# A change to a kernel

A Trainium2 kernel in raw Bass for eight cores. Each change is traced through the code before it is run; then its result is given, and at the end why.

## The inputs

From the reference program:

~~~python
D_MODEL = 1024
BATCH = 8
SEQ = 2048
DEPTH = 2
N_MIXERS = 2
GMLP_CHUNK = 128
GMLP_WIDTH = 2 * D_MODEL
GMLP_GROUPS = 8
GMLP_GROUP_DIM = GMLP_WIDTH // GMLP_GROUPS
N_HEADS = 8
HEAD_DIM = D_MODEL // N_HEADS
MOBA_BLOCK = 256
MOBA_TOPK = 3
MOBA_QCHUNK = 16
ROPE_THETA = 10000.0
D_FF = 2816
CONV_WIDTH = 3
EPS = 1e-6
NEG_INF = -1e30
N_A_LAYERS = (DEPTH + 1) // 2
N_B_LAYERS = DEPTH // 2
def setup_inputs(seed: int = 0) -> dict:
    key = jax.random.key(seed)
    ks = jax.random.split(key, 16)
    f32 = jnp.float32
    nrm = lambda k, shape, s: jax.random.normal(k, shape, f32) * s
    return {
        "x": nrm(ks[0], (BATCH, SEQ, D_MODEL), 1.0),
        "mix_norm": 1.0 + nrm(ks[1], (DEPTH, D_MODEL), 0.05),
        "a_w_in": nrm(ks[2], (N_A_LAYERS, D_MODEL, 2 * GMLP_WIDTH), D_MODEL ** -0.5),
        "a_v_gain": 1.0 + nrm(ks[3], (N_A_LAYERS, GMLP_WIDTH), 0.05),
        "a_w_s": nrm(ks[4], (N_A_LAYERS, GMLP_GROUPS, GMLP_CHUNK, GMLP_CHUNK), GMLP_CHUNK ** -0.5),
        "a_b_s": 1.0 + nrm(ks[5], (N_A_LAYERS, GMLP_GROUPS, GMLP_CHUNK), 0.1),
        "a_w_out": nrm(ks[6], (N_A_LAYERS, GMLP_WIDTH, D_MODEL), GMLP_WIDTH ** -0.5),
        "b_w_qkv": nrm(ks[7], (N_B_LAYERS, D_MODEL, 3 * D_MODEL), D_MODEL ** -0.5),
        "b_w_o": nrm(ks[8], (N_B_LAYERS, D_MODEL, D_MODEL), D_MODEL ** -0.5),
        "ffn_norm": 1.0 + nrm(ks[9], (DEPTH, D_MODEL), 0.05),
        "ffn_w_up": nrm(ks[10], (DEPTH, D_MODEL, 2 * D_FF), D_MODEL ** -0.5),
        "ffn_conv_w": nrm(ks[11], (DEPTH, CONV_WIDTH, 2 * D_FF), CONV_WIDTH ** -0.5),
        "ffn_conv_b": nrm(ks[12], (DEPTH, 2 * D_FF), 0.02),
        "ffn_w_down": nrm(ks[13], (DEPTH, D_FF, D_MODEL), D_FF ** -0.5),
        "final_norm": 1.0 + nrm(ks[14], (D_MODEL,), 0.05),
    }
~~~

## The kernel

This version passes the check below. Parts that the changes do not touch are left out, as marked.

~~~python
import numpy as np
import concourse.bass as bass
import concourse.mybir as mybir
from concourse.bass_utils import run_bass_kernel_spmd
F32 = mybir.dt.float32
BF16 = mybir.dt.bfloat16
I32 = mybir.dt.int32
AF = mybir.ActivationFunctionType
ALU = mybir.AluOpType
AX = mybir.AxisListType
D = 1024
SEQ = 2048
NB = 8
DFF = 2816
EPS = 1e-6
ROPE_THETA = 10000.0
BIG = 3.0e38
SLOTS = 4
C_GAIN = 0
C_VG = 40
C_CW = 56
C_CB = C_CW + 264
C_WS = C_CB + 88
C_BB = C_WS + 1024
C_LATE = C_CW
NCONST = C_BB + 1024
# ... lines 27 to 33 left out
    for dc in range(8):
# ... lines 35 to 48 left out
def slab_offsets():
    offs = {}
    o = 0
    for k, n in slab_defs().items():
        offs[k] = (o, n)
        o += n
    return offs, o
class Signal:
    def __init__(self, nc, name, steps, by=1):
        self.sem = nc.alloc_semaphore(name)
        self.at = {step: by * (n + 1) for n, step in enumerate(steps)}
        self.last = by * len(self.at)
NORMS = (0, 2, 1, 3, 4)
HALVES = range(2)
TILES = range(4)
CHUNKS = range(8)
HEADS = range(8)
def act_squares(g, tt, c):
    return g != 0 or tt == 0 and c % 2 == 0
SQ = [(0, tt, c) for tt in TILES for c in CHUNKS]
SQ += [(2, tt, c) for c in CHUNKS for tt in range(2)] + [(2, tt, c) for tt in (2, 3) for c in CHUNKS]
SQ += [(g, tt, c) for g in (1, 3, 4) for tt in TILES for c in CHUNKS]
SQ_SLOT = {k: n % 4 for n, k in enumerate(k for k in SQ if k[0] != 3)}
SQ_BEFORE = {k: m for m, k in zip([k for k in SQ if k[0] != 3], [k for k in SQ if k[0] != 3][4:])}
for _tt in TILES:
    for _c in CHUNKS:
        SQ_SLOT[3, _tt, _c] = _c
        if _tt:
            SQ_BEFORE[3, _tt, _c] = (3, _tt - 1, _c)
NT = [(g, tt) for g in NORMS for tt in TILES]
SUMS_BEHIND = {4: ((1, 6), (1, 7)), 5: ((0, 0), (0, 1)), 6: ((0, 2), (0, 3), (0, 4)), 7: ((0, 5),)}
def tile_by_tile(tiles):
    return [(dc, tt) for dc in range(4) for tt in tiles] + [(dc, tt) for tt in tiles for dc in range(4, 8)]
def mixed_behind(p):
    lag = 5 if p <= 6 else max(0, 5 - (p - 5) // 2)
    return p - lag
def mix_after(p):
    return range(max(0, mixed_behind(p - 1) + 1), mixed_behind(p) + 1) if p > 0 else range(max(0, mixed_behind(0) + 1))
STEPS = [(t, n) for t in TILES for n in range(2 * t + 2)]
NS = len(STEPS)
UNITS = [("k", 0), ("k", 1), ("k", 2), ("k", 3), ("q", 2), ("q", 3), ("q", 0), ("q", 1), ("v", 0), ("v", 1), ("v", 2), ("v", 3)]
AHEAD = 2
FIRST_UNITS = (8, 9, 10, 0, 1, 2, 4, 3, 5, 6, 7, 11)
OTHER_UNITS = (0, 1, 8, 2, 3, 9, 4, 5, 10, 6, 7, 11)
def units_of(h):
    return FIRST_UNITS if h == 0 else OTHER_UNITS
def ropes_of(h):
    return [u for u in units_of(h) if u < 8]
ROPE = {(h, u): 8 * h + n for h in range(8) for n, u in enumerate(ropes_of(h))}
ROPES = sorted(ROPE, key=ROPE.get)
def first_col(t, n):
    return 256 if n == 2 * t + 1 else 0
def masked_cols(t, n):
    if t < 2 or n > 2 * t:
        return None
    return (256, 512) if n == 2 * t else (0, 512)
def chunks_in(h, i):
    if h == 7:
        return []
    first = i + sum(STEPS[k][1] == 0 for k in range(i))
    return [first, first + 1] if STEPS[i][1] == 0 else [first]
OUT_IN_LAST = {4: (0, 0, 2), 5: (0, 2, 4), 6: (0, 4, 6), 7: (0, 6, 7), 8: (0, 7, 8),
               9: (1, 0, 2), 10: (1, 2, 4), 11: (1, 4, 5), 12: (1, 5, 6), 13: (1, 6, 7), 14: (1, 7, 8),
               15: (2, 0, 2), 16: (2, 2, 4), 17: (2, 4, 6), 18: (2, 6, 7), 19: (2, 7, 8)}
def extras_in(h, i):
    if h < 7:
        return []
    x = [("out", *at) for at in {1: [(6, 3)], 3: [(7, 0)], 8: [(7, 1)], 13: [(7, 2)]}.get(i, [])]
    if h == 7 and i in OUT_IN_LAST:
        tt, a, b = OUT_IN_LAST[i]
        x += [("wo", 1, tt, dc) for dc in range(a, b)]
    if h == 7 and i in (9, 15):
        x.append(("stat", 0 if i == 9 else 1))
    return x
def beside_scores(h, i):
    if i == 1:
        return [("flip", h, 0), ("flip", h, 1)]
    if h == 7:
        return []
    if i == 5:
        return ([("out", h - 1, 3, 1)] if h not in (0, 4) else []) + [("out", h, 0, 0)]
    return {11: [("out", h, 1, 0)], 19: [("gate", h + 1, 0), ("out", h, 2, 1)]}.get(i, [])
HALF_OF = {x[:3] if x[0] == "out" else x[:2]: (h * NS + i, x[-1])
           for h in range(8) for i in range(NS) for x in beside_scores(h, i)}
def extras_behind(h):
    if h % 4 != 3:
        return []
    if h == 3:
        return [("wo", 0, tt, dc) for tt in range(3) for dc in range(8)] + [("out", 3, 3)] + [("wo", 0, 3, dc) for dc in range(8)]
    last = [("wo", 1, 3, dc) for dc in range(8)]
    return [("out", 7, 3)] + last + [("stat", 2), ("stat", 3)]
# ... lines 140 to 146 left out
    bank, before, last = {}, {}, {}
# ... lines 148 to 150 left out
        bank[user], before[user], last[b] = b, last.get(b), user
    return bank, before
BANK, BEFORE = bank_users()
def turned_in_order():
    order = []
    for h in range(8):
        for i in range(NS):
            ahead = step_ahead(h, i, AHEAD)
            order += beside_scores(*ahead) if ahead else []
            order += extras_in(h, i)
        order += extras_behind(h)
    return [x[1:3] for x in order if x[0] == "out"]
def bank_done_before(h, i):
    t, n = STEPS[i]
    if n == 2 * t + 1:
        return h, t, 0
    if n == 0 and t > 0:
        return h, t - 1, 1
    if n == 0 and h > 0:
        return h - 1, 3, 1
    return None
def step_ahead(h, i, by):
    g = h * NS + i + by
    return (g // NS, g % NS) if g < 8 * NS else None
def slab_order():
    seq = []
    for half in HALVES:
# ... lines 178 to 180 left out
    def ffn(l):
        for G in range(2):
            yield from (("Wup%d_%d" % (l, G * 11 + j), 0) for j in range(11))
            yield from (("Wd%d_%d_%d" % (l, G, dc), 0) for dc in range(8 if G == 0 else 4))
# ... lines 185 to 192 left out
def build_nc():
    nc = bass.Bass("TRN2", target_bir_lowering=False)
    offs, WTOT = slab_offsets()
    xT_d = nc.dram_tensor("xT", [8, 128, SEQ], F32, kind="ExternalInput").ap()
    consts_d = nc.dram_tensor("consts", [128, NCONST], F32, kind="ExternalInput").ap()
    wts_d = nc.dram_tensor("wts", [128, WTOT], F32, kind="ExternalInput").ap()
    out_d = nc.dram_tensor("outT", [8, 128, SEQ], F32, kind="ExternalOutput").ap()
    tab_d = nc.dram_tensor("ropetab", [2, 128, SEQ], F32, kind="Internal").ap()
    mask_d = nc.dram_tensor("maskrows", [8, 8, 1024], BF16, kind="Internal").ap()
    SB_LIMIT = 227328
    sb_off = [16512]
    def alloc(name, shape, dt, at=None):
        n = 2 if dt == BF16 else 4
        for s_ in shape[1:]:
            n *= s_
        off = sb_off[0] if at is None else at
        off = (off + 63) // 64 * 64
        assert off + n <= SB_LIMIT, (name, off, n)
        t = nc.alloc_sbuf_tensor_at(name, list(shape), dt, offset=off)
        if at is None:
            sb_off[0] = off + n
        return t
    hT = alloc("hT", [128, 8, SEQ], F32)
# ... lines 216 to 219 left out
    ones = alloc("ones", [128, 128], BF16)
# ... lines 221 to 230 left out
    ARENA = sb_off[0]
# ... lines 232 to 236 left out
    t1 = alloc("t1", [128, 2, 512], F32)
# ... lines 238 to 248 left out
    R = 3
# ... lines 250 to 258 left out
    sqb = alloc("sqb", [128, 4, 512], BF16)
# ... lines 260 to 268 left out
    sqb3 = alloc("sqb3", [128, 8, 512], BF16, at=set_at)
# ... lines 270 to 280 left out
    assert sb_off[0] <= conv_at + 11264
    sb_off[0] = conv_at + 11264 + 16384
    mrep2 = alloc("mrep2", [128, 4, 512], BF16)
    mrep3.append(alloc("mrep3_1", [128, 3, 512], BF16))
    late = cst_at + 4 * C_WS
    r2 = alloc("r2", [128, 2, 512], F32, at=late)
    an = alloc("an", [128, 2, 2, 2, 128], BF16, at=late + 4096)
    mrow = alloc("mrow", [8, 1024], BF16, at=late + 6144)
    cm = alloc("cm", [128, 128], BF16, at=wsb_at)
    mrep3d = alloc("mrep3d", [128, 256], BF16, at=wsb_at + 1024)
    gm = alloc("gm", [128, 8, 8], F32, at=small_at)
    rank = alloc("rank", [128, 8, 8], F32, at=small_at + 256)
    negb = alloc("negb", [128, 8, 8], F32, at=small_at + 512)
# ... lines 294 to 296 left out
    pair = [nc.alloc_psum_tensor("pair%d" % i, [128, 2, 512], F32) for i in range(2)]
    single = [nc.alloc_psum_tensor("pb%d" % i, [128, 512], F32) for i in range(4, 8)]
# ... lines 299 to 301 left out
    O_STEP = 132
    SIX = {0: (0, 1, 2, 3, 4, 5), 1: (0, 1, 2, 3, 6, 7)}
    STAT = {0: (6, 7), 2: (6, 7), 1: (4, 5), 4: (6, 7)}
    def sig(name, steps, by=1):
        return Signal(nc, name, steps, by)
    SLABS = slab_order()
    SLAB_AT = {key: i for i, key in enumerate(SLABS)}
    w_landed = [sig("w_landed%d" % s, [i for i in range(len(SLABS)) if i % SLOTS == s], 16) for s in range(SLOTS)]
    def slab(name, turn=0):
        i = SLAB_AT[(name, turn)]
        return wslots[i % SLOTS], w_landed[i % SLOTS].sem, w_landed[i % SLOTS].at[i]
# ... lines 313 to 320 left out
    SINCOS = [(w, n) for n in range(1) for w in ("sin", "cos")] + [(w, n) for w in ("sin", "cos") for n in range(1, 6)]
    setup = sig("setup", ["ident", "ones", "eps", "msk", "half", "freq0", "sign", "wsb"])
    angle = sig("angle", SINCOS + ["signed"])
    masks_set = sig("masks_set", ["cm", "elig", "negb", "ones_v0", "ones_v1"])
    table = sig("table", ["freq", "sin", "cos"])
    sq_act = sig("sq_act", [k for k in SQ if act_squares(*k)])
    sq_dve = sig("sq_dve", [k for k in SQ if not act_squares(*k)])
    stat_mm = sig("stat_mm", SQ)
    rs_ln = sig("rs_ln", NT)
    rs_ok = sig("rs_ok", NT)
    y_dve = sig("y_dve", [(g, tt, c) for g, tt in NT for c in CHUNKS])
    VB = [(half, vb, ch) for half in HALVES for vb in range(4) for ch in CHUNKS]
    UT = [(half, fc, tt) for half in HALVES for fc in range(16) for tt in range(2)]
    WO_ORDER = [[(dc, tt) for dc in CHUNKS for tt in range(2)], tile_by_tile(range(2))]
    WO = [(half, dc, tt) for half in HALVES for dc, tt in WO_ORDER[half]]
# ... lines 336 to 340 left out
    LG = [(l, G) for l in range(2) for G in range(2)]
    UP = [(l, G, n) for l, G in LG for n in range(44)]
    DN_ORDER = [[(dc, tt) for dc in CHUNKS for tt in TILES], tile_by_tile(TILES)]
    DN = [(l, G, dc, tt) for l, G in LG for dc, tt in DN_ORDER[G]]
# ... lines 345 to 350 left out
    HU = [(h, u) for h in HEADS for u in units_of(h)]
    ST = [(h, i) for h in HEADS for i in range(NS)]
    OB = [(h, t, x) for h in HEADS for t in TILES for x in range(2)]
    OT = turned_in_order()
    WB = [(hg, tt, dc) for hg in range(2) for tt in TILES for dc in CHUNKS]
# ... lines 356 to 373 left out
    for half in HALVES:
# ... lines 375 to 379 left out
        for dc in range(8 if half == 0 else 4):
# ... lines 381 to 384 left out
        for dc in range(8 if G == 0 else 4):
# ... lines 386 to 392 left out
    def wait_h(e, g, tt, c):
        if g == 0:
            e.wait_ge(x_in[tt, c // 4].sem, x_in[tt, c // 4].last)
        elif g == 2:
            e.wait_ge(wo_add.sem, wo_add.at[tt // 2, c, tt % 2])
        elif g == 3:
            e.wait_ge(wb_add.sem, wb_add.at[1, tt, c])
        else:
            e.wait_ge(dn_add.sem, dn_add.at[0 if g == 1 else 1, 1, c, tt])
    def ts(tt):
        return slice(tt * 512, (tt + 1) * 512)
    def gain(g, c):
        return cst[:, C_GAIN + g * 8 + c:C_GAIN + g * 8 + c + 1]
    def cw(l, chunk, k):
        o = C_CW + (l * 44 + chunk) * 3 + k
        return cst[:, o:o + 1]
    def cb(l, chunk):
        o = C_CB + l * 44 + chunk
        return cst[:, o:o + 1]
    def bank_of(*user):
        return a_bank[BANK[user]]
    def beside(key, cols):
        g, half = HALF_OF[key]
        return pair[g % 2][:, half, 0:cols]
    def out_place(h, t):
        if ("out", h, t) in BANK:
            return bank_of("out", h, t)[:, 0:256].bitcast(BF16)
        return beside(("out", h, t), 256).bitcast(BF16)
    def gate_place(h):
        return bank_of("gate", h)[:, 0:64] if h == 0 else beside(("gate", h), 64)
    def flip_place(h, half):
        return pair[(h * NS + 1) % 2][0:8, half, 0:256].bitcast(BF16)
    scale = float(128 ** -0.5)
    def pe_sums(e, g, tt, cs):
        bank = bank_of("stat", tt)[:, :] if g == 3 else pb[STAT[g][tt % 2]]
        for c in cs:
            if c == 0 and g == 3:
                pe_take(e, "stat", tt)
            elif c == 0 and tt >= 2:
                e.wait_ge(rs_ln.sem, rs_ln.at[g, tt - 2])
            if act_squares(g, tt, c):
                e.wait_ge(sq_act.sem, sq_act.at[g, tt, c])
            else:
                e.wait_ge(sq_dve.sem, sq_dve.at[g, tt, c])
            if (g, tt, c) == (0, 0, 0):
                e.wait_ge(setup.sem, setup.at["ones"])
            e.matmul(bank, lhsT=ones[:, :], rhs=(sqb3 if g == 3 else sqb)[:, SQ_SLOT[g, tt, c], :], start=c == 0,
                     stop=c == 7).then_inc(stat_mm.sem, 1)
    def pe_wait_y(e, g, tt, c):
        e.wait_ge(y_dve.sem, y_dve.at[g, tt, c])
    def pe_gmlp_v(e, half):
        for vb in range(4):
            wv = []
# ... lines 446 to 472 left out
        fc, tt = p // 2, p % 2
# ... lines 474 to 485 left out
        fc, tt = q // 2, q % 2
# ... lines 487 to 499 left out
    def pe_gmlp_out(e, half):
        for m, (dc, tt) in enumerate(WO_ORDER[half]):
            if half == 1 and dc >= 4:
                wt = wxo[dc - 4]
                if tt == 0:
                    e.wait_ge(wx_landed[dc - 4].sem, wx_landed[dc - 4].at["Wo"])
            else:
                wt, landed, value = slab("Wo%d" % dc, half)
# ... lines 508 to 511 left out
                e.wait_ge(us_ok.sem, us_ok.at[half, 15, tt])
            if m >= 6:
                e.wait_ge(wo_add.sem, wo_add.at[(half, *WO_ORDER[half][m - 6])])
            for k in range(16):
                mm = e.matmul(pb[m % 6], lhsT=wo[:, k, :], rhs=uT[:, k, ts(tt)], start=k == 0, stop=k == 15)
            mm.then_inc(wo_mm.sem, 1)
            if half == 0 and dc >= 1:
                pe_sums(e, 2, tt, (dc - 1,))
            if half == 1 and dc >= 4:
                for back, c in SUMS_BEHIND[dc]:
                    if tt >= back:
                        pe_sums(e, 2, 2 + tt - back, (c,))
    def pe_gmlp(e):
        for half in HALVES:
            pe_gmlp_v(e, half)
            for p in range(32):
                pe_gmlp_u(e, half, p)
                for q in mix_after(p):
                    pe_gmlp_mix(e, half, q)
            pe_gmlp_out(e, half)
    def pe_ffn(e, l):
        g = 2 + l
        for G in range(2):
            for j in range(11):
# ... lines 536 to 538 left out
                for tt in TILES:
                    n = 4 * j + tt
                    for b, w in enumerate("gu"):
# ... lines 542 to 544 left out
                        elif G == 1:
                            e.wait_ge(dn_add.sem, dn_add.at[l, 0, 6 + bank // 4, bank % 4])
                        elif l == 0 and bank < 6:
                            e.wait_ge(wo_add.sem, wo_add.at[(1, *WO_ORDER[1][(12, 13, 14, 15, 10, 11)[bank]])])
                        for k in CHUNKS:
                            if G == 0 and j == 0 and b == 0:
# ... lines 551 to 577 left out
    def pe_take(e, *user):
        before = BEFORE[user]
        if before is None:
            last = DN_ORDER[1][28 + BANK[user]]
            e.wait_ge(dn_add.sem, dn_add.at[(0, 1, *last)])
            return
        what, at = before[0], before[1:]
        if what == "unit" and at[1] < 8:
            e.wait_ge(r1_ok.sem, r1_ok.at[at])
        elif what == "unit":
            e.wait_ge(vh_ok.sem, vh_ok.at[at])
        elif what == "gate":
            e.wait_ge(gate_out.sem, gate_out.at[at[0]])
        elif what == "out":
            e.wait_ge(at_ok.sem, at_ok.at[at])
        elif what == "stat":
            e.wait_ge(rs_ln.sem, rs_ln.at[3, at[0]])
        else:
            e.wait_ge(wb_add.sem, wb_add.at[at])
    def pe_chunk(e, h, c):
        u, half = units_of(h)[c // 2], c % 2
        kind, tt = UNITS[u]
        bank = bank_of("unit", h, u)
# ... lines 601 to 625 left out
    def pe_gate(e, h, half=None):
        if h == 0:
            pe_take(e, "gate", h)
        e.wait_ge(km_ok.sem, km_ok.at[h])
        e.wait_ge(rope_ok.sem, rope_ok.at[h, 5])
        for a in range(8):
            mm = e.matmul(gate_place(h)[:, a * 8:(a + 1) * 8], lhsT=qT[h % 2][:, (8 + a) * 128:(9 + a) * 128], rhs=kmb[:, :],
                          start=True, stop=True)
        mm.then_inc(gate_mm.sem, 1)
    def pe_flip_mask(e, h, half):
        e.wait_ge(gate.sem, gate.at[h, "nm"])
        for a in range(4 * half, 4 * half + 4):
            mm = e.transpose(flip_place(h, half)[:, (a % 4) * 128:(a % 4 + 1) * 128], nm[:, a, :], ident[:, :])
        mm.then_inc(flip_mm.sem, 1)
    def pe_turn_out(e, h, t, half=None):
        if ("out", h, t) in BANK:
            pe_take(e, "out", h, t)
        e.wait_ge(an_ok.sem, an_ok.at[h, t, 1])
        turned = out_place(h, t)
        for ql in range(4):
            mm = e.transpose(turned[:, ql * 128:(ql + 1) * 128], an[:, t % 2, ql // 2, ql % 2, :], ident[:, :])
        mm.then_inc(turn_mm.sem, 1)
    def pe_wo(e, hg, tt, dc):
        wt, landed, value = slab("Wob%d_%d" % (hg, dc // 4))
        wo = wt[:, (dc % 4) * 512:(dc % 4 + 1) * 512].rearrange("p (k c) -> p k c", k=4)
        if tt == 0 and dc % 4 == 0:
            e.wait_ge(landed, value)
        if dc == 0:
            e.wait_ge(at_ok.sem, at_ok.at[hg * 4 + 3, tt])
        pe_take(e, "wo", hg, tt, dc)
        for k in range(4):
            mm = e.matmul(bank_of("wo", hg, tt, dc)[:, :], lhsT=wo[:, k, :], rhs=attnT[:, k, ts(tt)], start=k == 0, stop=k == 3)
        mm.then_inc(wb_mm.sem, 1)
    def pe_extra(e, what, *at):
        if what == "out":
            pe_turn_out(e, *at)
        elif what == "stat":
            pe_sums(e, 3, at[0], CHUNKS)
        else:
            pe_wo(e, *at)
# ... lines 666 to 691 left out
    def pe_pv(e, h, i):
# ... lines 693 to 702 left out
        for x in range(2):
            if n == 0 and h * 4 + t > 0:
                before = h * 4 + t - 1
                e.wait_ge(an_ok.sem, an_ok.at[before // 4, before % 4, x])
            for j in range(2):
                kt = 2 * n + j
# ... lines 709 to 731 left out
                pe_pv(e, h, i)
            for extra in extras_behind(h):
                if extra != ("stat", 3):
                    pe_extra(e, *extra)
    def square_slot_free(e, g, tt, c):
        if (g, tt, c) in SQ_BEFORE:
            e.wait_ge(stat_mm.sem, stat_mm.at[SQ_BEFORE[g, tt, c]])
    def act_square(e, g, tt, c):
        wait_h(e, g, tt, c)
        square_slot_free(e, g, tt, c)
        e.activation(out=(sqb3 if g == 3 else sqb)[:, SQ_SLOT[g, tt, c], :], in_=hT[:, c, ts(tt)], func=AF.Square).then_inc(sq_act.sem, 1)
    def rs_of(g, tt):
        return (rs3 if g == 3 else rs)[:, tt % 2, :]
    def act_rsqrt(e, g, tt):
        e.wait_ge(stat_mm.sem, stat_mm.at[g, tt, 7])
        if (g, tt) == (0, 0):
            e.wait_ge(setup.sem, setup.at["eps"])
        if tt >= 2 or g in (2, 1, 4):
            main = [k for k in NT if k[0] != 3]
            done = (g, tt - 2) if g == 3 else main[main.index((g, tt)) - 2]
            e.wait_ge(y_dve.sem, y_dve.at[(*done, 7)])
        bank = bank_of("stat", tt)[:, :] if g == 3 else pb[STAT[g][tt % 2]]
        e.activation(out=rs_of(g, tt), in_=bank, func=AF.Ln, scale=1.0 / D, bias=epst[:, :]).then_inc(rs_ln.sem, 1)
        e.wait_ge(rs_ln.sem, rs_ln.at[g, tt])
        e.activation(out=rs_of(g, tt), in_=rs_of(g, tt), func=AF.Exp, scale=-0.5).then_inc(rs_ok.sem, 1)
    def act_gmlp(e):
        for c in (0, 2, 4, 6):
            act_square(e, 0, 0, c)
        act_rsqrt(e, 0, 0)
        for half in HALVES:
            e.wait_ge(ssq_zero.sem, ssq_zero.at[half])
            for vb in range(4):
                for ch in CHUNKS:
# ... lines 765 to 772 left out
                    v = vtm[:, ch, vb * 512:(vb + 1) * 512]
                    e.activation(out=v, in_=pb[(vb * 8 + ch) % 6], func=AF.Gelu_apprx_tanh).then_inc(v_gelu.sem, 1)
                    e.wait_ge(v_gelu.sem, v_gelu.at[half, vb, ch])
                    e.activation(out=junk[:, :], in_=v, func=AF.Square, accum_out=ssq[:, ch, vb:vb + 1]).then_inc(v_sq.sem, 1)
            e.wait_ge(ss_sum.sem, ss_sum.at[half])
            e.activation(out=rv[:, :], in_=ss[:, :], func=AF.Sqrt, scale=1.0 / 2048, bias=epst[:, :]).then_inc(rv_sqrt.sem, 1)
            for p in range(32):
                fc, tt = p // 2, p % 2
                e.wait_ge(u_mm.sem, u_mm.at[half, fc, tt])
                e.activation(out=uT[:, fc, ts(tt)], in_=pb[p % 4], func=AF.Gelu_apprx_tanh).then_inc(u_gelu.sem, 1)
            if half == 0:
                e.wait_ge(setup.sem, setup.at["sign"])
                e.activation(out=s_pcol[:, 2:3], in_=s_pcol[:, 2:3], func=AF.Exp, scale=-float(np.log(ROPE_THETA)) / 64.0).then_inc(table.sem, 1)
                for c in CHUNKS:
                    for tt in range(2):
                        act_square(e, 2, tt, c)
                    if c == 4:
                        act_sincos(e, "sin", s_sin)
                act_sincos(e, "cos", s_cos)
            else:
                for c in CHUNKS:
                    act_square(e, 2, 2, c)
                act_rsqrt(e, 2, 2)
                for c in CHUNKS:
                    act_square(e, 2, 3, c)
                act_rsqrt(e, 2, 3)
    def act_sincos(e, w, dst):
        e.wait_ge(angle.sem, angle.at[w, 5])
        e.activation(out=dst[:, :], in_=dst[:, :], func=AF.Sin).then_inc(table.sem, 1)
    def act_ffn(e, l):
        for G in range(2):
            for n in range(44):
                j, tt, i = n // 4, n % 4, (44 * G + n) % R
                jj, c0 = G * 11 + j, 2 + 512 * (n % 4)
                for b, w, a, t, chunk in ((0, "g", ag, tg, jj), (1, "u", au, tu, 22 + jj)):
# ... lines 808 to 811 left out
                    elif G == 1:
                        e.wait_ge(tap.sem, tap.at[l, 0, 43, w + "0"])
                    e.activation(out=a[:, c0:c0 + 512], in_=bank[:, :], func=AF.Copy).then_inc(evac.sem, 1)
                    if n >= 3:
                        e.wait_ge(act_ok.sem, act_ok.at[l, G, n - 3])
                    elif G == 1:
                        e.wait_ge(act_ok.sem, act_ok.at[l, 0, 41 + n])
                    e.activation(out=t[:, i, :], in_=bank[:, :], func=AF.Identity, scale=cw(l, chunk, 2), bias=cb(l, chunk)).then_inc(evac.sem, 1)
                if n > 0:
                    act_gate(e, l, G, n - 1)
            act_gate(e, l, G, 43)
        for tt in TILES:
            for c in CHUNKS:
                act_square(e, 1 if l == 0 else 4, tt, c)
            act_rsqrt(e, 1 if l == 0 else 4, tt)
    def act_gate(e, l, G, n):
        i = (44 * G + n) % R
        e.wait_ge(tap.sem, tap.at[l, G, n, "g0"])
        e.activation(out=tg[:, i, :], in_=tg[:, i, :], func=AF.Gelu_apprx_tanh).then_inc(gate_gelu.sem, 1)
    def act_unit(e, h, u):
        kind, tt = UNITS[u]
        if kind == "v":
            e.wait_ge(unit_mm.sem, unit_mm.at[h, u])
            e.activation(out=vh[h % 2][:, tt * 4:(tt + 1) * 4, 0:128], in_=bank_of("unit", h, u)[:, :].rearrange("p (a c) -> p a c", a=4),
                         func=AF.Copy).then_inc(vh_ok.sem, 1)
        if u == 5:
            act_key_means(e, h)
    def act_key_means(e, h):
        e.wait_ge(rope_ok.sem, rope_ok.at[h, 3])
        e.wait_ge(km_zero.sem, km_zero.at[h])
        if h > 0:
            e.wait_ge(gate_mm.sem, gate_mm.at[h - 1])
        for n in range(8):
            e.activation(out=junk_k[:, n % 2, :], in_=kT[h % 2][:, n * 256:(n + 1) * 256], func=AF.Copy, accum_out=km32[:, n:n + 1]).then_inc(km_sum.sem, 1)
            if n >= 1:
                e.wait_ge(km_sum.sem, km_sum.at[h, n - 1])
        e.wait_ge(km_sum.sem, km_sum.at[h, 7])
        e.activation(out=kmb[:, :], in_=km32[:, :], func=AF.Copy, scale=1.0 / 256).then_inc(km_ok.sem, 1)
    def act_exp(e, h, i):
        c0, g = first_col(*STEPS[i]), h * NS + i
        e.wait_ge(score_mm.sem, score_mm.at[h, i])
        if g == 0:
            e.wait_ge(masks_set.sem, masks_set.at["negb"])
        if g >= 3:
            e.wait_ge(pv_mm.sem, pv_mm.at[(g - 3) // NS, (g - 3) % NS])
        e.activation(out=pT[g % 3][:, :, c0:512], in_=pair[g % 2][:, :, c0:512], func=AF.Exp, scale=scale).then_inc(p_exp.sem, 1)
    def act_turned(e, h, t):
        e.wait_ge(turn_mm.sem, turn_mm.at[h, t])
        if h == 4:
            e.wait_ge(wb_mm.sem, wb_mm.at[0, t, 7])
        e.activation(out=attnT[:, h % 4, ts(t)], in_=out_place(h, t), func=AF.Copy).then_inc(at_ok.sem, 1)
    def act_beside(e, h, i):
        for x in beside_scores(h, i):
            if x[0] == "out":
                act_turned(e, x[1], x[2])
            elif x[0] == "gate":
                act_gate_out(e, x[1])
            else:
                e.wait_ge(flip_mm.sem, flip_mm.at[h, x[2]])
                if h > 0:
                    e.wait_ge(mask_out.sem, mask_out.at[h - 1])
                e.activation(out=mrow[:, 512 * x[2]:512 * x[2] + 512], in_=flip_place(h, x[2]), func=AF.Copy).then_inc(mrow_ok.sem, 1)
    def act_gate_out(e, h):
        e.wait_ge(gate_mm.sem, gate_mm.at[h])
        if h > 0:
            e.wait_ge(gate.sem, gate.at[h - 1, "gm"])
        e.activation(out=graw[:, :], in_=gate_place(h), func=AF.Copy).then_inc(gate_out.sem, 1)
    def act_squares_of(e, extras):
        for extra in extras:
            if extra[0] == "wo" and extra[1] == 1 and act_squares(3, extra[2], extra[3]):
                act_square(e, 3, extra[2], extra[3])
# ... lines 883 to 913 left out
    def dve_setup(e):
        e.wait_ge(iota_done.sem, iota_done.at["io_f"])
        e.tensor_single_scalar(out=ident[:, :], in_=io_f[:, 0:128], scalar=0.0, op=ALU.is_equal).then_inc(setup.sem, 1)
        e.memset(ones[:, :], 1.0).then_inc(setup.sem, 1)
        e.memset(epst[:, :], EPS).then_inc(setup.sem, 1)
        e.tensor_single_scalar(out=msk[:, :], in_=io_f[:, 0:128], scalar=0.0, op=ALU.is_ge).then_inc(setup.sem, 1)
        e.wait_ge(iota_done.sem, iota_done.at["pcol"])
        e.tensor_single_scalar(out=s_pcol[:, 1:2], in_=s_pcol[:, 0:1], scalar=64.0, op=ALU.is_ge).then_inc(setup.sem, 1)
        e.wait_ge(setup.sem, setup.at["half"])
        e.scalar_tensor_tensor(out=s_pcol[:, 2:3], in0=s_pcol[:, 1:2], scalar=-64.0, in1=s_pcol[:, 0:1], op0=ALU.mult,
                               op1=ALU.add).then_inc(setup.sem, 1)
        e.tensor_scalar(out=s_pcol[:, 3:4], in0=s_pcol[:, 1:2], scalar1=-2.0, scalar2=1.0, op0=ALU.mult, op1=ALU.add).then_inc(setup.sem, 1)
    def dve_mixing_weights(e):
        e.wait_ge(setup.sem, setup.at["msk"])
        e.wait_ge(cst_in[1].sem, cst_in[1].last)
        e.tensor_tensor(out=wsb[:, :, :], in0=cst[:, C_WS:C_WS + 1024].rearrange("p (g t) -> p g t", g=8),
                        in1=msk[:, :].unsqueeze(1).to_broadcast([128, 8, 128]), op=ALU.mult).then_inc(setup.sem, 1)
# ... lines 931 to 946 left out
        elif n in (3, 4):
# ... lines 948 to 951 left out
    def dve_sign(e):
        e.wait_ge(table.sem, table.at["sin"])
        e.tensor_scalar(out=s_sin[:, :], in0=s_sin[:, :], scalar1=s_pcol[:, 3:4], scalar2=None, op0=ALU.mult).then_inc(angle.sem, 1)
    def dve_square(e, g, tt, c):
        if act_squares(g, tt, c):
            return
        wait_h(e, g, tt, c)
        square_slot_free(e, g, tt, c)
        e.tensor_tensor(out=(sqb3 if g == 3 else sqb)[:, SQ_SLOT[g, tt, c], :], in0=hT[:, c, ts(tt)], in1=hT[:, c, ts(tt)],
                        op=ALU.mult).then_inc(sq_dve.sem, 1)
    def dve_y(e, g, tt, cs):
        for c in cs:
            e.wait_ge(rs_ok.sem, rs_ok.at[g, tt])
            if (g, tt, c) == (0, 0, 0):
                e.wait_ge(cst_in[0].sem, cst_in[0].last)
            e.scalar_tensor_tensor(out=hT[:, c, ts(tt)] if g == 4 else yT[:, c, ts(tt)], in0=hT[:, c, ts(tt)], scalar=gain(g, c),
                                   in1=rs_of(g, tt), op0=ALU.mult, op1=ALU.mult).then_inc(y_dve.sem, 1)
    def dve_mixed(e, half, q):
        fc, tt = q // 2, q % 2
# ... lines 971 to 983 left out
    def dve_gmlp(e):
        e.memset(ssq[:, :, :], 0.0).then_inc(ssq_zero.sem, 1)
        for tt in TILES:
# ... lines 987 to 991 left out
        for half in HALVES:
# ... lines 993 to 1006 left out
            for m, (dc, tt) in enumerate(WO_ORDER[half]):
                gs = ts(half * 2 + tt)
                e.wait_ge(wo_mm.sem, wo_mm.at[half, dc, tt])
                e.tensor_tensor(out=hT[:, dc, gs], in0=pb[m % 6], in1=hT[:, dc, gs], op=ALU.add).then_inc(wo_add.sem, 1)
                if half == 0 and m < 12:
                    dve_angle(e, *SINCOS[m])
# ... lines 1013 to 1016 left out
    def dve_ffn(e, l):
# ... lines 1018 to 1021 left out
        for G in range(2):
            for n in range(44):
                i, c0, jj = (44 * G + n) % R, 2 + 512 * (n % 4), G * 11 + n // 4
                for k in (1, 0):
                    for w, a, t, chunk in (("g", ag, tg, jj), ("u", au, tu, 22 + jj)):
# ... lines 1027 to 1031 left out
                        e.scalar_tensor_tensor(out=t[:, i, :], in0=a[:, lo:lo + 512], scalar=cw(l, chunk, k), in1=t[:, i, :],
                                               op0=ALU.mult, op1=ALU.add).then_inc(tap.sem, 1)
                if n > 0:
                    dve_gate(e, l, G, n - 1)
            dve_gate(e, l, G, 43)
            banks = range(8) if G == 0 else SIX[1 - l]
            for m, (dc, tt) in enumerate(DN_ORDER[G]):
                e.wait_ge(dn_mm.sem, dn_mm.at[l, G, dc, tt])
                e.tensor_tensor(out=hT[:, dc, ts(tt)], in0=pb[banks[m % len(banks)]], in1=hT[:, dc, ts(tt)], op=ALU.add).then_inc(dn_add.sem, 1)
                if G == 1 and dc == 4 and tt >= 2:
                    dve_y(e, 1 if l == 0 else 4, tt - 2, (6, 7))
# ... lines 1043 to 1047 left out
    def dve_gate(e, l, G, n):
        i = (44 * G + n) % R
        e.wait_ge(gate_gelu.sem, gate_gelu.at[l, G, n])
        e.wait_ge(tap.sem, tap.at[l, G, n, "u0"])
        e.tensor_tensor(out=actT[:, n // 4, ts(n % 4)], in0=tg[:, i, :], in1=tu[:, i, :], op=ALU.mult).then_inc(act_ok.sem, 1)
    def dve_attn_consts(e):
        e.wait_ge(iota_done.sem, iota_done.at["blk"])
        e.tensor_scalar(out=cm[:, :], in0=kf[:, 0:128], scalar1=0.0, scalar2=BIG,
                        op0=ALU.is_ge, op1=ALU.mult).then_inc(masks_set.sem, 1)
        e.tensor_single_scalar(out=elig[:, :, :], in_=kf[:, 512:576].rearrange("p (a b) -> p a b", a=8), scalar=0.0,
                               op=ALU.is_ge).then_inc(masks_set.sem, 1)
        e.wait_ge(masks_set.sem, masks_set.at["elig"])
        e.tensor_scalar(out=negb[:, :, :], in0=elig[:, :, :], scalar1=-1.0, scalar2=1e30, op0=ALU.add, op1=ALU.mult).then_inc(masks_set.sem, 1)
        for s in range(2):
            e.memset(vh[s][:, :, 128:130], 1.0).then_inc(masks_set.sem, 1)
    def dve_rope(e, h, u):
        k, cols = ROPE[h, u], ts(UNITS[u][1])
        e.wait_ge(unit_mm.sem, unit_mm.at[h, u])
        if k == 0:
            e.wait_ge(cos_in.sem, cos_in.last)
            e.wait_ge(sin_in.sem, sin_in.last)
        if k >= 2:
            e.wait_ge(rope_ok.sem, rope_ok.at[ROPES[k - 2]])
        e.tensor_tensor(out=r2[0:64, k % 2, :], in0=bank_of("unit", h, u)[64:128, :], in1=sinT[64:128, cols], op=ALU.mult).then_inc(r2_ok.sem, 1)
        e.tensor_tensor(out=r2[64:128, k % 2, :], in0=bank_of("unit", h, u)[0:64, :], in1=sinT[0:64, cols], op=ALU.mult).then_inc(r2_ok.sem, 1)
        e.tensor_tensor(out=r1[:, k % 2, :], in0=bank_of("unit", h, u)[:, :], in1=cosT[:, cols], op=ALU.mult).then_inc(r1_ok.sem, 1)
    def dve_unit(e, h, u):
        if u < 8:
            dve_rope(e, h, u)
        if u == 4:
            if h > 0:
                e.wait_ge(km_ok.sem, km_ok.at[h - 1])
            e.memset(km32[:, :], 0.0).then_inc(km_zero.sem, 1)
    def dve_gates(e, h):
# ... lines 1082 to 1084 left out
        e.tensor_tensor(out=gm[:, :, :], in0=graw[:, :].rearrange("p (a b) -> p a b", a=8), in1=negb[:, :, :],
                        op=ALU.add).then_inc(gate.sem, 1)
        e.wait_ge(gate.sem, gate.at[h, "gm"])
        for a in range(8):
# ... lines 1089 to 1113 left out
    def dve_normalize(e, h, t, x):
        last = STEPS.index((t, 2 * t + x))
        e.wait_ge(pv_mm.sem, pv_mm.at[h, last])
        tiles = o_bank[x][:, 0:2 * O_STEP].rearrange("p (a c) -> p a c", a=2)
# ... lines 1118 to 1120 left out
        if n > 1:
            e.wait_ge(turn_mm.sem, turn_mm.at[(n - 2) // 4, (n - 2) % 4])
        e.reciprocal(out=rec[:, x, :], in_=tiles[:, :, 128]).then_inc(rec_ok.sem, 1)
        e.wait_ge(rec_ok.sem, rec_ok.at[h, t, x])
        e.tensor_tensor(out=an[:, t % 2, x, :, :], in0=tiles[:, :, 0:128], in1=rec[:, x, :].unsqueeze(2).to_broadcast([128, 2, 128]),
                        op=ALU.mult).then_inc(an_ok.sem, 1)
    def dve_wo(e, hg, tt, dc):
        e.wait_ge(wb_mm.sem, wb_mm.at[hg, tt, dc])
        if hg == 1:
            e.wait_ge(wb_add.sem, wb_add.at[0, tt, dc])
        e.tensor_tensor(out=hT[:, dc, ts(tt)], in0=bank_of("wo", hg, tt, dc)[:, :], in1=hT[:, dc, ts(tt)], op=ALU.add).then_inc(wb_add.sem, 1)
    def dve_extra(e, what, *at):
        if what == "wo":
            dve_wo(e, *at)
# ... lines 1135 to 1169 left out
    def pool_program(e):
        issued = [0]
        def load_through(key, ahead=SLOTS - 1):
            while issued[0] < min(SLAB_AT[key] + 1 + ahead, len(SLABS)):
                i = issued[0]
                name = SLABS[i][0]
                o, ne = offs[name]
                if i >= SLOTS:
                    done, step = slab_done[SLABS[i - SLOTS]]
                    e.wait_ge(done.sem, done.at[step])
                e.dma_start(out=wslots[i % SLOTS][:, 0:ne], in_=wts_d[:, o:o + ne]).then_inc(w_landed[i % SLOTS].sem, 16)
                issued[0] += 1
        def load_rest(name, turn, slots, first):
            for i in range(4):
                o, ne = offs[name % (4 + i)]
                e.dma_start(out=slots[i][:, 0:ne], in_=wts_d[:, o:o + ne]).then_inc(wx_landed[i].sem, 16)
        e.iota(io_f[:, :], pattern=[[1, 256]], base=0, channel_multiplier=-1, allow_small_or_imprecise_dtypes=True).then_inc(iota_done.sem, 1)
        e.iota(s_pcol[:, 0:1], pattern=[[0, 1]], base=0, channel_multiplier=1, allow_small_or_imprecise_dtypes=True).then_inc(iota_done.sem, 1)
        e.wait_ge(x_in[0, 0].sem, x_in[0, 0].last)
        load_through(("Wv0_1", 0), 0)
        e.wait_ge(x_in[1, 0].sem, x_in[1, 0].last)
        load_through(("Wv1_1", 0), 0)
        load_through(("Wo0", 0))
        e.wait_ge(s_mm.sem, s_mm.at[0, 15, 1])
        e.iota(s_kf[:, :], pattern=[[1, SEQ]], base=0, channel_multiplier=0, allow_small_or_imprecise_dtypes=True).then_inc(iota_done.sem, 1)
        load_through(("Wo0", 1))
        e.wait_ge(s_mm.sem, s_mm.at[1, 15, 1])
        load_rest("Wo%d", "Wo", wxo, 4)
        load_through(("Wup0_0", 0))
        load_through(("Wd0_1_0", 0))
        e.wait_ge(tap.sem, tap.at[0, 1, 43, "u0"])
        load_rest("Wd0_1_%d", 0, wxd, 4)
        load_through(("Wqk0", 0))
        e.wait_ge(dn_mm.sem, dn_mm.at[0, 1, 7, 3])
        e.iota(kf[:, 0:128], pattern=[[1, 128]], base=0, channel_multiplier=-1, allow_small_or_imprecise_dtypes=True).then_inc(iota_done.sem, 1)
        e.iota(kf[:, 512:576].rearrange("p (a b) -> p a b", a=8), pattern=[[1, 8], [-2, 8]], base=6, channel_multiplier=0,
               allow_small_or_imprecise_dtypes=True).then_inc(iota_done.sem, 1)
        for h in HEADS:
            load_through(("Wqk%d" % h, 0))
            for u in ropes_of(h):
# ... lines 1210 to 1213 left out
                e.tensor_tensor(out=(qT if kind == "q" else kT)[h % 2][:, ts(tt)], in0=r1[:, k % 2, :], in1=r2[:, k % 2, :],
                                op=ALU.add).then_inc(rope_ok.sem, 1)
            load_through(("Wvh%d" % h, 0))
        load_through(("Wob1_0", 0))
        load_through(("Wup1_0", 0))
        load_through(("Wd1_1_0", 0))
        e.wait_ge(tap.sem, tap.at[1, 1, 43, "u0"])
        load_rest("Wd1_1_%d", 1, wxd, 4)
    def sp_program(e):
        def load_x(tt, hf):
            e.dma_start(out=hT[:, 4 * hf:4 * hf + 4, ts(tt)], in_=xT_d[4 * hf:4 * hf + 4, :, ts(tt)].rearrange("c p t -> p c t")
                        ).then_inc(x_in[tt, hf].sem, 16)
        def landed(name):
            wt, sem, value = slab(name, 0)
            e.wait_ge(sem, value)
        load_x(0, 0)
        load_x(0, 1)
        e.dma_start(out=cst[:, 0:C_LATE], in_=consts_d[:, 0:C_LATE]).then_inc(cst_in[0].sem, 16)
        landed("Wv0_0")
        load_x(1, 0)
        load_x(1, 1)
        landed("Wv1_0")
        e.dma_start(out=cst[:, C_LATE:], in_=consts_d[:, C_LATE:]).then_inc(cst_in[1].sem, 16)
        load_x(2, 0)
        load_x(2, 1)
        landed("Wv2_0")
        load_x(3, 0)
        load_x(3, 1)
        e.wait_ge(angle.sem, angle.at["signed"])
        e.dma_start(out=tab_d[0], in_=s_sin[:, :]).then_inc(tab_out[0].sem, 16)
        e.wait_ge(table.sem, table.at["cos"])
        e.dma_start(out=tab_d[1], in_=s_cos[:, :]).then_inc(tab_out[1].sem, 16)
        for t_ in tab_out:
            e.wait_ge(t_.sem, t_.last)
        e.wait_ge(act_ok.sem, act_ok.at[0, 1, 43])
        e.dma_start(out=sinT[:, :], in_=tab_d[0]).then_inc(sin_in.sem, 16)
        e.dma_start(out=cosT[:, :], in_=tab_d[1]).then_inc(cos_in.sem, 16)
        for h in HEADS:
            e.wait_ge(mrow_ok.sem, mrow_ok.at[h, 1])
            e.dma_start(out=mask_d[h], in_=mrow[:, :]).then_inc(mask_out.sem, 16)
            e.wait_ge(mask_out.sem, mask_out.at[h])
            if h > 0:
                e.wait_ge(p_sel.sem, p_sel.at[h - 1, STEPS.index((2, 4))])
            e.dma_start(out=mrep2[:, :, :], in_=mask_d[h][0:4, 0:512].partition_broadcast(128)).then_inc(mask_in2.sem, 16)
            e.dma_start(out=mrep2d[:, :], in_=mask_d[h][4, 256:512].partition_broadcast(128)).then_inc(mask_in2.sem, 16)
            if h > 0:
                e.wait_ge(p_sel.sem, p_sel.at[h - 1, STEPS.index((3, 6))])
            for part in range(2):
                e.dma_start(out=mrep3[part][:, :, :], in_=mask_d[h][3 * part:3 * part + 3, 512:1024].partition_broadcast(128)
                            ).then_inc(mask_in3.sem, 16)
            e.dma_start(out=mrep3d[:, :], in_=mask_d[h][6, 768:1024].partition_broadcast(128)).then_inc(mask_in3.sem, 16)
        for tt in range(3):
            e.wait_ge(y_dve.sem, y_dve.at[4, tt, 7])
            e.dma_start(out=out_d[:, :, ts(tt)].rearrange("c p t -> p c t"), in_=hT[:, :, ts(tt)]).then_inc(out_done.sem, 16)
        for c in (0, 2, 4, 6):
            e.wait_ge(y_dve.sem, y_dve.at[4, 3, c + 1])
            e.dma_start(out=out_d[c:c + 2, :, ts(3)].rearrange("c p t -> p c t"), in_=hT[:, c:c + 2, ts(3)]).then_inc(out_done.sem, 16)
        e.wait_ge(out_done.sem, out_done.last)
    with nc.Block() as block:
        @block.tensor
        def _(e):
            pe_gmlp(e)
            pe_ffn(e, 0)
            pe_attn(e)
            pe_ffn(e, 1)
            pe_sums(e, 4, 3, (6, 7))
        @block.scalar
        def _(e):
            act_gmlp(e)
            act_ffn(e, 0)
            act_attn(e)
            act_ffn(e, 1)
        @block.vector
        def _(e):
            dve_setup(e)
            dve_gmlp(e)
            dve_ffn(e, 0)
            dve_attn(e)
            dve_ffn(e, 1)
        @block.gpsimd
        def _(e):
            pool_program(e)
        @block.sync
        def _(e):
            sp_program(e)
    return nc
def _kpc(w, nk):
    C = w.shape[1]
    return np.ascontiguousarray(w.reshape(nk, 128, C).transpose(1, 0, 2))
# ... lines 1303 to 1305 left out
    def put(name, arr):
        o, n = offs[name]
        wts[:, o:o + n] = arr.reshape(128, n)
# ... lines 1309 to 1316 left out
    for dc in range(8):
# ... lines 1318 to 1373 left out
~~~

## The check

Each version is built for the chip and then run in the instruction-level simulator with its race detector on. The run must end, and the outputs must be finite and agree with the reference within bounds. A version can fail by a data race, a semaphore race, a deadlock, NaN or inf, wrong values, a read of memory that it has not written, or a refusal by the build. The simulator fills memory that was never written with NaN and refuses most reads of bytes that still belong to an earlier tile.

## Change 1, to the kernel above

~~~diff
--- before.py
+++ after.py
@@ -66,17 +66,26 @@
 def act_squares(g, tt, c):
     return g != 0 or tt == 0 and c % 2 == 0
 SQ = [(0, tt, c) for tt in TILES for c in CHUNKS]
-SQ += [(2, tt, c) for c in CHUNKS for tt in range(2)] + [(2, tt, c) for tt in (2, 3) for c in CHUNKS]
-SQ += [(g, tt, c) for g in (1, 3, 4) for tt in TILES for c in CHUNKS]
-SQ_SLOT = {k: n % 4 for n, k in enumerate(k for k in SQ if k[0] != 3)}
-SQ_BEFORE = {k: m for m, k in zip([k for k in SQ if k[0] != 3], [k for k in SQ if k[0] != 3][4:])}
+SQ += [(2, tt, c) for c in CHUNKS for tt in range(2)]
+for _g, _tiles in ((2, (2, 3)), (1, TILES), (3, TILES), (4, TILES)):
+    _first = 0 if _g == 3 else 4
+    SQ += [(_g, tt, c) for c in range(_first) for tt in _tiles] + [(_g, tt, c) for tt in _tiles for c in range(_first, 8)]
+ADDED = [(g, tt, c) for g, tt, c in SQ if g in (1, 2, 4) and 0 < c < 6]
+SUMMED = [(g, tt, c) for g, tt, c in SQ if g in (0, 3) or c > 4]
+RING = [(g, tt, c) for g, tt, c in SQ if g == 0 or g != 3 and c > 0]
+SQ_SLOT = {k: n % 4 for n, k in enumerate(RING)}
+SQ_BEFORE = dict(zip(RING[4:], RING))
 for _tt in TILES:
     for _c in CHUNKS:
         SQ_SLOT[3, _tt, _c] = _c
         if _tt:
             SQ_BEFORE[3, _tt, _c] = (3, _tt - 1, _c)
+STAT_ORDER = [(0, tt, c) for tt in TILES for c in CHUNKS]
+STAT_ORDER += [(2, 0, 5), (2, 0, 6), (2, 1, 5), (2, 1, 6), (2, 0, 7), (2, 1, 7)]
+STAT_ORDER += [(g, tt, c) for g, tt, c in SUMMED if (g, tt) in ((2, 2), (2, 3)) or g == 1]
+STAT_ORDER += [k for k in SUMMED if k[0] == 3] + [k for k in SUMMED if k[0] == 4]
 NT = [(g, tt) for g in NORMS for tt in TILES]
-SUMS_BEHIND = {4: ((1, 6), (1, 7)), 5: ((0, 0), (0, 1)), 6: ((0, 2), (0, 3), (0, 4)), 7: ((0, 5),)}
+SUMS_BEHIND = {4: ((1, 6), (1, 7)), 5: (), 6: (), 7: ((0, 5),)}
 def tile_by_tile(tiles):
     return [(dc, tt) for dc in range(4) for tt in tiles] + [(dc, tt) for tt in tiles for dc in range(4, 8)]
 def mixed_behind(p):
@@ -284,6 +293,7 @@
     mrep3.append(alloc("mrep3_1", [128, 3, 512], BF16))
     late = cst_at + 4 * C_WS
     r2 = alloc("r2", [128, 2, 512], F32, at=late)
+    acc = alloc("acc", [128, 4, 512], F32, at=late)
     an = alloc("an", [128, 2, 2, 2, 128], BF16, at=late + 4096)
     mrow = alloc("mrow", [8, 1024], BF16, at=late + 6144)
     cm = alloc("cm", [128, 128], BF16, at=wsb_at)
@@ -325,7 +335,8 @@
     table = sig("table", ["freq", "sin", "cos"])
     sq_act = sig("sq_act", [k for k in SQ if act_squares(*k)])
     sq_dve = sig("sq_dve", [k for k in SQ if not act_squares(*k)])
-    stat_mm = sig("stat_mm", SQ)
+    stat_mm = sig("stat_mm", STAT_ORDER)
+    sq_added = sig("sq_added", ADDED)
     rs_ln = sig("rs_ln", NT)
     rs_ok = sig("rs_ok", NT)
     y_dve = sig("y_dve", [(g, tt, c) for g, tt in NT for c in CHUNKS])
@@ -399,6 +410,8 @@
             e.wait_ge(wb_add.sem, wb_add.at[1, tt, c])
         else:
             e.wait_ge(dn_add.sem, dn_add.at[0 if g == 1 else 1, 1, c, tt])
+    def total(g, tt):
+        return t1[:, tt % 2, :] if g == 2 else acc[:, tt, :]
     def ts(tt):
         return slice(tt * 512, (tt + 1) * 512)
     def gain(g, c):
@@ -426,17 +439,20 @@
     def pe_sums(e, g, tt, cs):
         bank = bank_of("stat", tt)[:, :] if g == 3 else pb[STAT[g][tt % 2]]
         for c in cs:
-            if c == 0 and g == 3:
+            first = c == (0 if g in (0, 3) else 5)
+            if first and g == 3:
                 pe_take(e, "stat", tt)
-            elif c == 0 and tt >= 2:
+            elif first and tt >= 2:
                 e.wait_ge(rs_ln.sem, rs_ln.at[g, tt - 2])
-            if act_squares(g, tt, c):
+            if (g, tt, c) in ADDED:
+                e.wait_ge(sq_added.sem, sq_added.at[g, tt, c])
+            elif act_squares(g, tt, c):
                 e.wait_ge(sq_act.sem, sq_act.at[g, tt, c])
             else:
                 e.wait_ge(sq_dve.sem, sq_dve.at[g, tt, c])
             if (g, tt, c) == (0, 0, 0):
                 e.wait_ge(setup.sem, setup.at["ones"])
-            e.matmul(bank, lhsT=ones[:, :], rhs=(sqb3 if g == 3 else sqb)[:, SQ_SLOT[g, tt, c], :], start=c == 0,
+            e.matmul(bank, lhsT=ones[:, :], rhs=(sqb3 if g == 3 else sqb)[:, SQ_SLOT[g, tt, c], :], start=first,
                      stop=c == 7).then_inc(stat_mm.sem, 1)
     def pe_wait_y(e, g, tt, c):
         e.wait_ge(y_dve.sem, y_dve.at[g, tt, c])
@@ -515,8 +531,8 @@
             for k in range(16):
                 mm = e.matmul(pb[m % 6], lhsT=wo[:, k, :], rhs=uT[:, k, ts(tt)], start=k == 0, stop=k == 15)
             mm.then_inc(wo_mm.sem, 1)
-            if half == 0 and dc >= 1:
-                pe_sums(e, 2, tt, (dc - 1,))
+            if half == 0 and dc == 7:
+                pe_sums(e, 2, tt, (5, 6))
             if half == 1 and dc >= 4:
                 for back, c in SUMS_BEHIND[dc]:
                     if tt >= back:
@@ -735,9 +751,18 @@
                     pe_extra(e, *extra)
     def square_slot_free(e, g, tt, c):
         if (g, tt, c) in SQ_BEFORE:
-            e.wait_ge(stat_mm.sem, stat_mm.at[SQ_BEFORE[g, tt, c]])
+            before = SQ_BEFORE[g, tt, c]
+            if before in ADDED and before[2] < 5:
+                e.wait_ge(sq_added.sem, sq_added.at[before])
+            else:
+                e.wait_ge(stat_mm.sem, stat_mm.at[before])
     def act_square(e, g, tt, c):
         wait_h(e, g, tt, c)
+        if g in (1, 2, 4) and c == 0:
+            if g == 2 and tt >= 2:
+                e.wait_ge(sq_added.sem, sq_added.at[2, tt - 2, 5])
+            e.activation(out=total(g, tt), in_=hT[:, c, ts(tt)], func=AF.Square).then_inc(sq_act.sem, 1)
+            return
         square_slot_free(e, g, tt, c)
         e.activation(out=(sqb3 if g == 3 else sqb)[:, SQ_SLOT[g, tt, c], :], in_=hT[:, c, ts(tt)], func=AF.Square).then_inc(sq_act.sem, 1)
     def rs_of(g, tt):
@@ -790,12 +815,7 @@
                         act_sincos(e, "sin", s_sin)
                 act_sincos(e, "cos", s_cos)
             else:
-                for c in CHUNKS:
-                    act_square(e, 2, 2, c)
-                act_rsqrt(e, 2, 2)
-                for c in CHUNKS:
-                    act_square(e, 2, 3, c)
-                act_rsqrt(e, 2, 3)
+                act_squares_by_tile(e, 2, (2, 3))
     def act_sincos(e, w, dst):
         e.wait_ge(angle.sem, angle.at[w, 5])
         e.activation(out=dst[:, :], in_=dst[:, :], func=AF.Sin).then_inc(table.sem, 1)
@@ -820,10 +840,15 @@
                 if n > 0:
                     act_gate(e, l, G, n - 1)
             act_gate(e, l, G, 43)
-        for tt in TILES:
-            for c in CHUNKS:
-                act_square(e, 1 if l == 0 else 4, tt, c)
-            act_rsqrt(e, 1 if l == 0 else 4, tt)
+        act_squares_by_tile(e, 1 if l == 0 else 4, TILES)
+    def act_squares_by_tile(e, g, tiles):
+        for c in range(4):
+            for tt in tiles:
+                act_square(e, g, tt, c)
+        for tt in tiles:
+            for c in range(4, 8):
+                act_square(e, g, tt, c)
+            act_rsqrt(e, g, tt)
     def act_gate(e, l, G, n):
         i = (44 * G + n) % R
         e.wait_ge(tap.sem, tap.at[l, G, n, "g0"])
@@ -1064,6 +1089,7 @@
         k, cols = ROPE[h, u], ts(UNITS[u][1])
         e.wait_ge(unit_mm.sem, unit_mm.at[h, u])
         if k == 0:
+            e.wait_ge(sq_added.sem, sq_added.at[1, 3, 5])
             e.wait_ge(cos_in.sem, cos_in.last)
             e.wait_ge(sin_in.sem, sin_in.last)
         if k >= 2:
@@ -1183,6 +1209,19 @@
             for i in range(4):
                 o, ne = offs[name % (4 + i)]
                 e.dma_start(out=slots[i][:, 0:ne], in_=wts_d[:, o:o + ne]).then_inc(wx_landed[i].sem, 16)
+        def add_square(g, tt, c):
+            e.wait_ge(sq_act.sem, sq_act.at[g, tt, c])
+            if (g, tt, c) != ADDED[0]:
+                e.wait_ge(sq_added.sem, sq_added.at[g, tt, c] - 1)
+            square = sqb[:, SQ_SLOT[g, tt, c], :]
+            e.tensor_tensor(out=square if c == 5 else total(g, tt), in0=total(g, tt), in1=square, op=ALU.add).then_inc(sq_added.sem, 1)
+        def add_squares(g, tiles):
+            for c in (1, 2, 3):
+                for tt in tiles:
+                    add_square(g, tt, c)
+            for tt in tiles:
+                for c in (4, 5):
+                    add_square(g, tt, c)
         e.iota(io_f[:, :], pattern=[[1, 256]], base=0, channel_multiplier=-1, allow_small_or_imprecise_dtypes=True).then_inc(iota_done.sem, 1)
         e.iota(s_pcol[:, 0:1], pattern=[[0, 1]], base=0, channel_multiplier=1, allow_small_or_imprecise_dtypes=True).then_inc(iota_done.sem, 1)
         e.wait_ge(x_in[0, 0].sem, x_in[0, 0].last)
@@ -1192,14 +1231,21 @@
         load_through(("Wo0", 0))
         e.wait_ge(s_mm.sem, s_mm.at[0, 15, 1])
         e.iota(s_kf[:, :], pattern=[[1, SEQ]], base=0, channel_multiplier=0, allow_small_or_imprecise_dtypes=True).then_inc(iota_done.sem, 1)
+        for c in CHUNKS:
+            load_through(("Wo%d" % c, 0))
+            if 0 < c < 6:
+                for tt in range(2):
+                    add_square(2, tt, c)
         load_through(("Wo0", 1))
         e.wait_ge(s_mm.sem, s_mm.at[1, 15, 1])
         load_rest("Wo%d", "Wo", wxo, 4)
         load_through(("Wup0_0", 0))
+        add_squares(2, (2, 3))
         load_through(("Wd0_1_0", 0))
         e.wait_ge(tap.sem, tap.at[0, 1, 43, "u0"])
         load_rest("Wd0_1_%d", 0, wxd, 4)
         load_through(("Wqk0", 0))
+        add_squares(1, TILES)
         e.wait_ge(dn_mm.sem, dn_mm.at[0, 1, 7, 3])
         e.iota(kf[:, 0:128], pattern=[[1, 128]], base=0, channel_multiplier=-1, allow_small_or_imprecise_dtypes=True).then_inc(iota_done.sem, 1)
         e.iota(kf[:, 512:576].rearrange("p (a b) -> p a b", a=8), pattern=[[1, 8], [-2, 8]], base=6, channel_multiplier=0,
@@ -1219,6 +1265,7 @@
         load_through(("Wd1_1_0", 0))
         e.wait_ge(tap.sem, tap.at[1, 1, 43, "u0"])
         load_rest("Wd1_1_%d", 1, wxd, 4)
+        add_squares(4, TILES)
     def sp_program(e):
         def load_x(tt, hf):
             e.dma_start(out=hT[:, 4 * hf:4 * hf + 4, ts(tt)], in_=xT_d[4 * hf:4 * hf + 4, :, ts(tt)].rearrange("c p t -> p c t")
~~~

### Trace

1. The diff, hunk by hunk.
   - Module tables: `SQ` reorders g=2 (tiles 2,3), 1 and 4. New `ADDED`, `SUMMED`, `RING` and `STAT_ORDER`; `SQ_SLOT` and `SQ_BEFORE` are rebuilt; `SUMS_BEHIND` is shortened.
   - `acc` [128,4,512] F32 is allocated at `late`.
   - `stat_mm` is relisted and semaphore `sq_added` is new.
   - `total` picks `t1` for g=2, else `acc`.
   - `pe_sums` starts at c=5 outside g=0 and 3; `pe_gmlp_out` sums at dc=7.
   - `square_slot_free` and `act_square`: new waits; c=0 goes to `total`.
   - `act_squares_by_tile` replaces two loops.
   - `dve_rope` waits on `sq_added` at k=0.
   - Pool gains adds in four places.

2. Space and tenants of `acc`. C_WS = 56+264+88 = 408, or byte 1632, which rounds to 1664 if `cst_at` is a multiple of 64. `acc` takes 8192 bytes, ending at 9856. `cst` has 2456 floats = 9824 bytes, and the next aligned buffer starts at 9856. `mrow` (1632+6144 = 7776, rounded to 7808, plus 2048) already ends at 9856. The conv constants end at 1632, below `acc`. So `acc` covers only WS, BB, `r2`, `an` and `mrow`.

3. Do signal orders match issue orders? ACT for tiles (2,3): c0..c3 over both tiles, then c4..7 per tile; `SQ` lists the same. g=3 has `_first` 0, so it stays tile by tile.
   - `ADDED` for g=2 begins (2,0,1),(2,1,1),(2,0,2); the Pool loop over c, then tt, agrees. `add_squares` gives c1,c2,c3 over tiles, then 4,5 per tile, as listed.
   - `STAT_ORDER`: PE at dc=7 issues (2,0,5),(2,0,6), then (2,1,5),(2,1,6). The c=7 sums of tiles 0,1 are in unseen lines (probably `pe_gmlp_v`); the old list had (2,0,7) before (2,1,7), as the new one does.
   - Half 1: tt=0, dc=7 gives (2,2,5); tt=1, dc=4 gives (2,2,6),(2,2,7); tt=1, dc=7 gives (2,3,5). Consistent. Part of the rest, and the sums of `pe_ffn`, lie in unseen lines.

4. Square slots. `RING` has 32 entries of g=0, then (2,0,1)=32, (2,1,1)=33, up to (2,1,7)=45.
   - (2,0,1) is preceded by (0,3,4): `stat_mm`. (2,0,5) is preceded by (2,0,3): c<5, so `sq_added`. (2,0,7) is preceded by (2,0,5), which PE reads: `before[2] < 5` is false, so `stat_mm`.
   - Middle: (2,2,1)=46 after (2,0,6); (2,2,5)=53 after (2,3,2), an add; (2,3,5)=57 after (2,2,5), a sum.
   - g=1: (1,0,1)=60 after (2,3,4), an add; (1,0,4)=72 after (1,0,3). g=4 starts at 88 after (1,3,4).
   Each predecessor is in the signal its branch selects, so no key is missing, and each wait names the slot's final reader.

5. Is the c=5 slot safe? ACT writes it, Pool waits `sq_act`, adds in place (`out=square if c == 5`), and PE waits `sq_added`, since (g,tt,5) is in `ADDED`. Chunks 6 and 7 wait `sq_act`. The bank opens with `start=first` at c=5 and stops at c=7. Six squares plus two give all eight chunks once.

6. Pool operands: all SBUF, fp32 plus bf16, output fp32 or bf16, elementwise. No PSUM, which the Trainium skill bars for GpSimd. Each add waits for the previous one through `at - 1`, so the read-modify-write of `total` is ordered without relying on Pool program order. The c=0 write precedes c=1 on ACT, whose queue the Trainium skill calls strict FIFO, and `sq_act` at c=1 counts it.

7. `t1`, half 0: could the mixing still use it? ACT's c=0 write waits `wo_add.at[0,0,tt]`, which DVE posts after its mixing. Half 1: DVE's mixing presumably rewrites `t1` (`dve_mixed` is partly unseen), and no new DVE wait appears. Is Pool's read of (2,1,5) ordered before it? PE at dc=7, tt=1 waits `sq_added.at[2,1,5]` and only then starts half 1, so half-1 `s_mm`, which a mixed result needs, comes after. For tiles 2 and 3 ACT waits `sq_added.at[2, tt - 2, 5]` and the half-1 `wo_add`. Closed.

8. After g=2, FFN buffers may lie over `t1`. ACT enters `act_ffn` only after `act_rsqrt(2,3)`, which needs `stat_mm` (2,3,7), behind PE's wait for (2,3,5). DVE's first FFN writes are in unseen lines, as is whether `dve_angle` uses `t1`; neither is guessed.

9. `acc`, g=1: ACT waits `dn_add`, posted by DVE after its use of WS and BB. Next tenants: `r2` waits `sq_added.at[1,3,5]`, the last g=1 add; `an` follows it on DVE; `mrow` comes after gate work that depends on the ropes. g=4: `r2` is read by Pool before `rope_ok`, `an` by PE before turns ACT waited for, `mrow` by a DMA SP waits out (`mask_out`) before the mask loads. All precede FFN 1's `dn_add`.

10. Deadlock, half 0. At c, Pool loads through Wo_c+3, needing at most Wo_(c-1) finished, then waits `sq_act(2,tt,c)`, which needs `wo_add(0,c,tt)`; Wo_c is already loaded. By c=4 Wo7 is issued. PE at dc=7 waits the add of (2,0,5), needing Wo5 and earlier adds. ACT's sine after c=4 needs angle sin 5, reached at m=6 (dc=3). (2,0,7) waits `stat_mm(2,0,5)`, issued after the dc=7, tt=0 matmuls that its own input needs anyway. No cycle.

11. Half 1. Wup0_0..3 need Wo0..3 finished, which needs no add. Adds then follow chunks 1..3. ACT's `act_rsqrt(2,2)` needs (2,2,7), summed at dc=4, tt=1; after it come (2,3,4), (2,3,5), Pool's add, and PE's wait at dc=7, tt=1. Acyclic.

12. FFN ends. `load_through(("Wqk0", 0))` reaches Wqk0+3 and needs Wd0_1_3 finished; dc 0..3 run first for all tiles. Chunks 1..3 of four tiles thus exist before any sum at dc=7. (1,1,4) waits the add of (1,0,4), earlier in Pool's order. y for tile 0 needs only tile 0's sums. For g=4 all slabs are issued before the adds.

13. Weighing. No fault was found. The riskiest access is Pool's read-modify-write of `t1` against half 1's mixing; PE's wait on `sq_added.at[g, tt, c]` at dc=7 closes it. Residual doubt lies in the unseen overlays and sums. The expectation is that the check is met.

Verdict before the run: it passes the check (chance of passing: 85 in 100).

### Result

The version passed the check. It also gave the right result on a Trainium2 chip.

## Why change 1 passed

A near version deadlocked:

~~~text
DeadlockException: Deadlock detected!
simulate(): machine quiescent with 5 timeline(s) still parked — deadlock:
  Core 0: PE waits for ACT, ACT waits for PE.
  Core 0: PE is stuck at I-8749 (EventSemaphore, just before kernel.py:455): sq_act (Sem128) is 76 and must be >= 101. ACT I-14019 (Activation, kernel.py:767) would add 1, but comes 5 instructions after I-14014, where ACT is stuck; 55 more instructions would add to it.
  Core 0: ACT is stuck at I-14014 (EventSemaphore, just before kernel.py:882): score_mm (Sem175) is 152 and must be >= 153. PE I-8776 (Matmult, kernel.py:705) would add 1, but comes 27 instructions after I-8749, where PE is stuck; 7 more instructions would add to it.
[cut]
~~~

From that version to this one:

~~~diff
--- before.py
+++ after.py
@@ -68,7 +68,7 @@
 SQ = [(0, tt, c) for tt in TILES for c in CHUNKS]
 SQ += [(2, tt, c) for c in CHUNKS for tt in range(2)]
-for _g, _tiles in ((2, (2, 3)), (1, TILES), (4, TILES)):
-    SQ += [(_g, tt, c) for c in range(4) for tt in _tiles] + [(_g, tt, c) for tt in _tiles for c in range(4, 8)]
-SQ += [(3, tt, c) for tt in TILES for c in CHUNKS]
+for _g, _tiles in ((2, (2, 3)), (1, TILES), (3, TILES), (4, TILES)):
+    _first = 0 if _g == 3 else 4
+    SQ += [(_g, tt, c) for c in range(_first) for tt in _tiles] + [(_g, tt, c) for tt in _tiles for c in range(_first, 8)]
 ADDED = [(g, tt, c) for g, tt, c in SQ if g in (1, 2, 4) and 0 < c < 6]
 SUMMED = [(g, tt, c) for g, tt, c in SQ if g in (0, 3) or c > 4]
~~~

`Signal` numbers each step by its place in the list, so `sq_act.at` is right only if `SQ` lists squares in the order ACT issues them. ACT runs `act_attn(e)` (g=3) before `act_ffn(e, 1)` (g=4). The line `for _g, _tiles in ((2, (2, 3)), (1, TILES), (3, TILES), (4, TILES)):` lists them so, and `_first = 0 if _g == 3 else 4` keeps g=3 tile by tile.

Counts: 4 squares for g=0, 32 for g=2 and 32 for g=1 make 68, so (3,0,0) is 69. The near version listed g=4 first: 68 + 32 + 1 = 101, the value PE demands in the message. ACT stood at 76, which is 68 plus the eight squares of tile 0 of g=3, so the data PE wanted was already there. PE's wait stands before `score_mm` 153; ACT needs 153 (head 7, step 12, as 7 × 20 + 13) before its later squares. Each waits for the other. The total of 132 squares leaves 56 after 76, matching the message's 1 plus 55 more.

`RING` and `ADDED` omit g=3 and `STAT_ORDER` filters by group, so slots, adds and sums do not depend on this placement. The rule comes from the code, confirmed by the message.

The trace in hindsight. The forecast was right. Step 3 asked the deciding question, whether signal order matches issue order, but settled only part of it: "g=3 has `_first` 0, so it stays tile by tile" is true, yet the place of g=3 before g=4 and the value 69 were not checked, though the `SQ` loop and the block's call order are printed. Step 13 named `t1` as the riskiest access instead. 

Steps 3, 7, 8, 9 and 12 leaned on left-out lines: the sums in `pe_ffn`, DVE's use of `t1`, the path from gates to `mrow`, and sums at dc=7. The pass shows no fault in these for the simulator run, and the chip run gave right results.

To carry over. When a change reorders a list from which semaphore values are counted, check each engine's issue order across whole groups as well as inside them, and compute the first value of every group.
